# A change to a kernel

A Trainium2 kernel in Tile for eight cores. Each change is traced through the code before it is run; then its result is given, and at the end why.

## The reference

~~~python
import jax, jax.numpy as jnp
from jax import lax
import numpy as np
D_MODEL = 1024
BATCH = 1
SEQ = 2048
DEPTH = 1
CHUNK = 64
HEAD_DIM = 64
N_HEADS_SB = 4
N_HEADS_CH = 8
CONV_CH = 256
CONV_WIDTH = 3
N_PREV_CHUNKS = 8
BAND = (N_PREV_CHUNKS + 1) * CHUNK
REL_CLIP = 128
Q_BLOCK = 128
D_SB = N_HEADS_SB * HEAD_DIM
D_CH = N_HEADS_CH * HEAD_DIM
D_MIX = D_SB + D_CH + CONV_CH
D_IN = 3 * D_SB + 3 * D_CH + 3 * CONV_CH
N_OUT_GROUPS = D_MIX // HEAD_DIM
D_FF = ((8 * D_MODEL // 3 + 255) // 256) * 256
EPS = 1e-6
kernel_name = "hybrid_stickbreak_chunkattn_shortconv_block"
def rmsnorm(x, w):
    xf = x.astype(jnp.float32)
    y = xf * lax.rsqrt(jnp.mean(xf * xf, axis=-1, keepdims=True) + EPS)
    return (y * w.astype(jnp.float32)).astype(x.dtype)
def group_rmsnorm(y, w):
    b, s, _ = y.shape
    yg = y.astype(jnp.float32).reshape(b, s, N_OUT_GROUPS, HEAD_DIM)
    yg = yg * lax.rsqrt(jnp.mean(yg * yg, axis=-1, keepdims=True) + EPS)
    return (yg.reshape(b, s, D_MIX) * w.astype(jnp.float32)).astype(y.dtype)
def to_heads(t):
    b, s, _ = t.shape
    return t.reshape(b, s, -1, HEAD_DIM).transpose(0, 2, 1, 3)
def from_heads(t):
    b, h, s, d = t.shape
    return t.transpose(0, 2, 1, 3).reshape(b, s, h * d)
def stick_breaking_attention(q, k, v):
    b, h, s, d = q.shape
    n = s // Q_BLOCK
    qb = (q.astype(jnp.float32) * (d ** -0.5)).reshape(b, h, n, Q_BLOCK, d)
    kb = k.astype(jnp.float32).reshape(b, h, n, Q_BLOCK, d)
    vb = v.astype(jnp.float32).reshape(b, h, n, Q_BLOCK, d)
    idx = jnp.arange(Q_BLOCK)
    after_mat = (idx[:, None] > idx[None, :]).astype(jnp.float32)
    diag_mask = idx[None, :] < idx[:, None]
    out = jnp.zeros((b, h, n, Q_BLOCK, d), jnp.float32)
    carry = jnp.zeros((b, h, n, Q_BLOCK), jnp.float32)
    for o in range(n):
        z = jnp.einsum('bhnqd,bhnkd->bhnqk', qb[:, :, o:], kb[:, :, :n - o])
        log_rest = jax.nn.log_sigmoid(-z)
        if o == 0:
            log_rest = jnp.where(diag_mask, log_rest, 0.0)
        after = jnp.einsum('bhnqj,js->bhnqs', log_rest, after_mat) + carry[:, :, o:, :, None]
        w = jnp.exp(jax.nn.log_sigmoid(z) + after)
        if o == 0:
            w = jnp.where(diag_mask, w, 0.0)
        out = out.at[:, :, o:].add(jnp.einsum('bhnqk,bhnkd->bhnqd', w, vb[:, :, :n - o]))
        carry = carry.at[:, :, o:].add(jnp.sum(log_rest, axis=-1))
    return out.reshape(b, h, s, d).astype(v.dtype)
def chunked_relpos_attention(q, k, v, rel_bias):
    b, h, s, d = q.shape
    nc = s // CHUNK
    pad = N_PREV_CHUNKS * CHUNK
    qc = (q.astype(jnp.float32) * (d ** -0.5)).reshape(b, h, nc, CHUNK, d)
    kpad = jnp.pad(k, ((0, 0), (0, 0), (pad, 0), (0, 0))).reshape(b, h, nc + N_PREV_CHUNKS, CHUNK, d)
    vpad = jnp.pad(v, ((0, 0), (0, 0), (pad, 0), (0, 0))).reshape(b, h, nc + N_PREV_CHUNKS, CHUNK, d)
    band_idx = jnp.arange(nc)[:, None] + jnp.arange(N_PREV_CHUNKS + 1)[None, :]
    kb = kpad[:, :, band_idx].reshape(b, h, nc, BAND, d).astype(jnp.float32)
    vb = vpad[:, :, band_idx].reshape(b, h, nc, BAND, d).astype(jnp.float32)
    scores = jnp.einsum('bhcqd,bhckd->bhcqk', qc, kb)
    p = jnp.arange(CHUNK)[:, None]
    m = jnp.arange(BAND)[None, :]
    rel = jnp.clip(N_PREV_CHUNKS * CHUNK + p - m, -REL_CLIP, REL_CLIP) + REL_CLIP
    bias = rel_bias.astype(jnp.float32)[:, rel]
    valid = jnp.repeat(band_idx >= N_PREV_CHUNKS, CHUNK, axis=1)
    scores = jnp.where(valid[None, None, :, None, :], scores + bias[None, :, None], -jnp.inf)
    probs = jax.nn.softmax(scores, axis=-1)
    out = jnp.einsum('bhcqk,bhckd->bhcqd', probs, vb)
    return out.reshape(b, h, s, d).astype(v.dtype)
def short_conv_mixer(gate_b, gate_c, xc, conv_w):
    hc = gate_c * xc
    y = lax.conv_general_dilated(
        hc, conv_w[:, None, :].astype(hc.dtype), window_strides=(1,),
        padding=[(CONV_WIDTH - 1, 0)], dimension_numbers=('NWC', 'WIO', 'NWC'),
        feature_group_count=CONV_CH)
    return gate_b * y
def swiglu(x, w_gate, w_up, w_down):
    return (jax.nn.silu(x @ w_gate) * (x @ w_up)) @ w_down
def setup_float32(seed: int = 0) -> dict:
    key = jax.random.key(0)
    ks = jax.random.split(key, 14)
    f32 = jnp.float32
    def gain(k, n):
        return 1.0 + 0.02 * jax.random.normal(k, (DEPTH, n), f32)
    return {
        "x": jax.random.normal(ks[0], (BATCH, SEQ, D_MODEL), f32),
        "attn_norm_w": gain(ks[1], D_MODEL),
        "w_in": jax.random.normal(ks[2], (DEPTH, D_MODEL, D_IN), f32) * D_MODEL ** -0.5,
        "q_norm_w": gain(ks[3], HEAD_DIM),
        "k_norm_w": gain(ks[4], HEAD_DIM),
        "rel_bias": 0.1 * jax.random.normal(ks[5], (DEPTH, N_HEADS_CH, 2 * REL_CLIP + 1), f32),
        "conv_w": jax.random.normal(ks[6], (DEPTH, CONV_WIDTH, CONV_CH), f32) * CONV_WIDTH ** -0.5,
        "out_norm_w": gain(ks[7], D_MIX),
        "w_out": jax.random.normal(ks[8], (DEPTH, D_MIX, D_MODEL), f32) * D_MIX ** -0.5,
        "ffn_norm_w": gain(ks[9], D_MODEL),
        "w_gate": jax.random.normal(ks[10], (DEPTH, D_MODEL, D_FF), f32) * D_MODEL ** -0.5,
        "w_up": jax.random.normal(ks[11], (DEPTH, D_MODEL, D_FF), f32) * D_MODEL ** -0.5,
        "w_down": jax.random.normal(ks[12], (DEPTH, D_FF, D_MODEL), f32) * D_FF ** -0.5,
    }
def reference_float32(x, attn_norm_w, w_in, q_norm_w, k_norm_w, rel_bias, conv_w, out_norm_w,
              w_out, ffn_norm_w, w_gate, w_up, w_down):
    widths = [D_SB] * 3 + [D_CH] * 3 + [CONV_CH] * 3
    split_points = [int(v) for v in np.cumsum(widths)[:-1]]
    for l in range(DEPTH):
        h = rmsnorm(x, attn_norm_w[l])
        proj = h @ w_in[l]
        (q_a, k_a, v_a, q_b, k_b, v_b, g_b, g_c, x_c) = jnp.split(proj, split_points, axis=-1)
        y_sb = from_heads(stick_breaking_attention(to_heads(q_a), to_heads(k_a), to_heads(v_a)))
        qh = rmsnorm(to_heads(q_b), q_norm_w[l])
        kh = rmsnorm(to_heads(k_b), k_norm_w[l])
        y_ch = from_heads(chunked_relpos_attention(qh, kh, to_heads(v_b), rel_bias[l]))
        y_cv = short_conv_mixer(g_b, g_c, x_c, conv_w[l])
        y = group_rmsnorm(jnp.concatenate([y_sb, y_ch, y_cv], axis=-1), out_norm_w[l])
        x = x + y @ w_out[l]
        x = x + swiglu(rmsnorm(x, ffn_norm_w[l]), w_gate[l], w_up[l], w_down[l])
    return x
_drawn_inputs = setup_float32
def setup_float32(seed=0):
    import zlib
    import numpy as np
    out = dict(_drawn_inputs(seed))
    spreads = {}
    factors = {'q_norm_w': 4.525,
     'k_norm_w': 5.723,
     'out_norm_w': 3.726,
     'ffn_norm_w': 5.106,
     'rel_bias': 3.528}
    for name, (base, spread) in spreads.items():
        noise = np.random.default_rng([zlib.crc32(name.encode()), seed]).standard_normal(out[name].shape)
        drawn = base * np.exp(spread * noise) if base else spread * noise
        out[name] = __import__('jax').numpy.asarray(drawn.astype(out[name].dtype))
    for name, factor in factors.items():
        out[name] = (out[name] * factor).astype(out[name].dtype)
    return out
def setup_inputs():
    return {k: jnp.asarray(v).astype(jnp.bfloat16) for k, v in setup_float32(0).items()}
def reference(**inputs):
    out = reference_float32(**{k: v.astype(jnp.float32) for k, v in inputs.items()})
    return jax.tree.map(lambda v: v.astype(jnp.bfloat16), out)
~~~

## The kernel

This version passes the check below.

~~~python
from contextlib import ExitStack
import numpy as np
import concourse.bass as bass
import concourse.tile as tile
from concourse import mybir
from concourse.kernels.custom_comms.operand import get_peer_info
from concourse.libnrt import TRN2_NUM_CORES_PER_NODE, ArmIdentity
ARMS = [ArmIdentity(k, n=TRN2_NUM_CORES_PER_NODE) for k in range(TRN2_NUM_CORES_PER_NODE)]
AT = {a.logical: a.pa for a in ARMS}
BF = mybir.dt.bfloat16
FP = mybir.dt.float32
HF = mybir.dt.float16
AF = mybir.ActivationFunctionType
OP = mybir.AluOpType
AX = mybir.AxisListType
EPS = 1e-6
GROUPS = [list(range(8))]
NEG = -30000.0
def input_shard_spec():
    chip = ("core_a", "core_b", "hbm")
    return {"rel_bias": (None, chip, None), "x": (None, chip, None)}
def kernel(tc, ins, outs):
    nc = tc.nc
    out = outs[0]
    pidg = nc.gpsimd.partition_id()
    def dep(after, before):
        tc.add_manual_dep(
            after.ins, before.ins.name,
            mybir.DependencyInfo(mybir.DependencyClass.NoSync, mybir.DependencyReason.DATA),
            reason="order",
        )
    state = {"load": None, "phase": []}
    def act_phase(name):
        ld = nc.scalar.preload_act_table_set(name)
        for i in state["phase"]:
            dep(ld, i)
        state["load"] = ld
        state["phase"] = [ld]
    def act(*a, **k):
        i = nc.scalar.activation(*a, **k)
        dep(i, state["load"])
        state["phase"].append(i)
        return i
    with (
        tc.sbuf_pool(name="const", bufs=1) as cp,
        tc.sbuf_pool(name="wts", bufs=1) as wp,
        tc.sbuf_pool(name="act", bufs=1) as ap,
        tc.sbuf_pool(name="work", bufs=2) as kp,
        tc.tile_pool(name="dram", bufs=1, space=bass.MemoryType.DRAM) as dp,
        tc.psum_pool(name="ps", bufs=1) as pp,
        tc.manual_schedule(engines={mybir.EngineType.PE, mybir.EngineType.Activation, mybir.EngineType.DVE}),
    ):
        g = nc.gpsimd
        v = nc.vector
        mm = nc.tensor.matmul
        KQ, V0, VW = 384, 384, 132
        HAL = KQ + 2 * VW
        MSG = HAL + 4
        def et(name, dt=FP):
            return pp.tile([128, 512 if dt == FP else 1024], dt, name=name, tag="e", bufs=6)
        def ot(name):
            return pp.tile([128, 512], FP, name=name, tag="o", bufs=2)
        def rows(a):
            return a.rearrange("(r p) -> r p", p=128)
        onw = ins["out_norm_w"]
        prm0 = cp.tile([8, 128], BF, name="prm0")
        prq = cp.tile([1, 128], BF, name="prq")
        prm = cp.tile([32, 128], BF, name="prm")
        prh = cp.tile([1, 128], BF, name="prh")
        rbrow = cp.tile([1, 384], BF, name="rbrow")
        rbt = cp.tile([1, 384], BF, name="rbt")
        ident = cp.tile([128, 128], BF, name="ident")
        identh = cp.tile([128, 128], HF, name="identh")
        zer = cp.tile([128, 512], BF, name="zer")
        v.memset(zer[:], 0.0)
        v.memset(prm[:], 0.0)
        v.memset(rbt[:], 0.0)
        nc.scalar.dma_start(out=prm0[:], in_=rows(ins["attn_norm_w"][0, :]))
        nc.scalar.dma_start(out=prq[:, 0:64], in_=ins["q_norm_w"][0:1, :])
        nc.scalar.dma_start(out=prq[:, 64:128], in_=ins["k_norm_w"][0:1, :])
        act_phase("natural_log_exp_and_others")
        x = ins["x"]
        xr = ap.tile([128, 2, 1024], BF, name="xr")
        for t in range(2):
            nc.sync.dma_start(out=xr[:, t, :], in_=x[0, t * 128:(t + 1) * 128, :])
        table = np.zeros((8, 128, 16), np.float32)
        for c in range(8):
            if c < 7:
                table[c, :, 8 + c + 1] = 1.0
            table[c, :, 1] = float(c % 2)
            table[c, :, 2] = 1.0 - float(c % 2)
            table[c, :, 3] = float((c // 2) % 2)
            table[c, :, 4] = 1.0 - float((c // 2) % 2)
            for i in range(2):
                table[c, 64 + 2 * c + i, 5 + i] = -1.0
                table[c, 96 + 2 * c + i, 5 + i] = -1.0
        tab = nc.inline_tensor(table, name="core_table")
        ct = cp.tile([128, 16], FP, name="ct")
        g.memset(ident[:], 0.0)
        g.affine_select(out=ident[:], in_=ident[:], pattern=[[-1, 128]], compare_op=OP.not_equal, fill=1.0, base=0, channel_multiplier=1)
        v.tensor_copy(out=identh[:], in_=ident[:])
        g.dma_start(out=ct[:], in_=tab[bass.ds(pidg, 1), :, :].rearrange("c p n -> (c p) n"))
        g.dma_start(out=rbrow[0:1, 0:257], in_=ins["rel_bias"][0, 0:1, :])
        g.dma_start(out=prm[8:16, :], in_=rows(ins["ffn_norm_w"][0, :]))
        g.dma_start(out=prm[16:24, :], in_=rows(onw[0, :]))
        g.dma_start(out=prm[24:30, :], in_=ins["conv_w"][0].rearrange("w (r p) -> (w r) p", p=128))
        g.dma_start(out=prh[0:1, 0:64], in_=onw[0:1, bass.ds(pidg * 64 + 256, 64)])
        g.dma_start(out=prh[0:1, 64:128], in_=onw[0:1, bass.ds((pidg // 2) * 64, 64)])
        w_in = ins["w_in"][0].rearrange("(k p) n -> p k n", p=128)
        wi = {}
        def w8(shape, name):
            return wp.tile(shape, BF, name=name, tag="w8", bufs=9)
        def ldw(*parts):
            t = w8([128, 8, 512], "wi")
            o = 0
            for a, n in parts:
                nc.sync.dma_start(out=t[:, :, o:o + n], in_=w_in[:, :, a:a + n])
                for q in range(0, n, 64):
                    wi[a + q] = (t, o + q)
                o += n
        def wcol(k, c0, n):
            t, o = wi[c0]
            return t[:, k, o:o + n]
        ldw((0, 512))
        ldw((768, 256), (1280, 256))
        ldw((1024, 256), (1536, 256))
        ldw((1792, 512))
        ldw((512, 256), (2304, 256))
        ldw((2560, 512))
        anti = cp.tile([128, 128], BF, name="anti")
        blk = cp.tile([128, 128], BF, name="blk")
        wm65 = cp.tile([65, 128], BF, name="wm65")
        negT = cp.tile([128, 128], HF, name="negT")
        dmask = kp.tile([128, 128], FP, name="dmask", tag="b2", bufs=4)
        farm = cp.tile([128, 64], BF, name="farm")
        fark = cp.tile([128, 64], BF, name="fark")
        cw = cp.tile([128, 144], HF, name="cw")
        H = cp.tile([128, 256], BF, name="H")
        def sel(t, base, pat, cm, cmp, fill):
            g.affine_select(out=t[:], in_=t[:], pattern=pat, compare_op=cmp, fill=fill, base=base, channel_multiplier=cm)
        g.memset(anti[:], 0.0)
        sel(anti, -127, [[1, 128]], 1, OP.not_equal, 1.0)
        g.memset(negT[:], -1.0)
        sel(negT, 0, [[-1, 128]], 1, OP.is_ge, 0.0)
        g.memset(dmask[:], 1.0)
        sel(dmask, 0, [[1, 128]], -1, OP.is_gt, 0.0)
        srcA = ap.tile([128, 8, MSG], HF, name="srcA", tag="t8a", bufs=1)
        recvA = ap.tile([128, 8, MSG], HF, name="recvA", tag="t11", bufs=1)
        qa = ap.tile([128, 2048], HF, name="qa")
        ka = ap.tile([128, 2048], HF, name="ka")
        mp = ap.tile([128, 16, 65], BF, name="mp")
        mx = cp.tile([128, 16], FP, name="mx")
        mxd = cp.tile([128, 16], FP, name="mxd")
        g.memset(mp[:], 0.0)
        g.memset(wm65[0:64, :], 1.0 / 64)
        g.memset(wm65[64:65, :], EPS)
        g.memset(farm[0:64, :], 0.0)
        g.memset(farm[64:128, :], NEG)
        g.memset(fark[0:64, :], NEG)
        g.memset(fark[64:128, :], 0.0)
        g.memset(cw[:], 0.0)
        g.memset(cw[:, 64:80], 1.0)
        g.memset(cw[:, 96:112], 1.0)
        v.memset(blk[:], 0.0)
        v.memset(blk[0:64, 0:64], 1.0 / 64)
        v.memset(blk[64:128, 64:128], 1.0 / 64)
        v.memset(mx[:], 3.0e38)
        v.memset(srcA[64:128, :, 256:384], 0.0)
        for t in range(2):
            v.memset(srcA[:, :, V0 + t * VW + 64:V0 + t * VW + 65], 1.0)
            v.memset(srcA[:, :, V0 + t * VW + 129:V0 + t * VW + 132], 0.0)
        g.memset(qa[64:128, :], 0.0)
        g.memset(ka[64:128, :], 0.0)
        g.memset(ka[64:65, :], 1.0)
        cols = cp.tile([128, 40], FP, name="cols")
        nw = cp.tile([128, 8], FP, name="nw")
        pw = et("pw")
        def warm(n, cnt=512):
            for _ in range(n):
                mm(pw[:, 0:cnt], lhsT=zer[:, 0:128], rhs=zer[:, 0:cnt], start=True, stop=True)
        warm(12)
        xT = ap.tile([128, 8, 256], HF, name="xT", tag="t4a", bufs=1)
        def rms_rows(src, n, d, tag):
            junk = kp.tile([128, 1024], BF, name="junk", tag="b2", bufs=4)
            st = kp.tile([128, 4], FP, name="st" + tag, bufs=4)
            h = d // 2
            v.tensor_tensor_reduce(out=junk[0:n, h:d], in0=src[:, h:d], in1=src[:, h:d], scale=1.0 / d, scalar=EPS,
                                   op0=OP.mult, op1=OP.add, accum_out=st[0:n, 3:4])
            act(junk[0:n, 0:h], src[:, 0:h], AF.Square, accum_out=st[0:n, 0:1])
            act(st[0:n, 1:2], st[0:n, 0:1], AF.Ln, bias=st[0:n, 3:4], scale=1.0 / d)
            act(st[0:n, 2:3], st[0:n, 1:2], AF.Exp, scale=-0.5)
            return st[0:n, 2:3]
        def bcol(c0, n, m):
            return cols[:, c0:c0 + n].unsqueeze(2).to_broadcast([128, n, m])
        xss = []
        pt = et("pt", BF)
        nc.tensor.transpose(pt[:, 0:8], prm0[:, :], ident[0:8, 0:8])
        for t in range(2):
            r = rms_rows(xr[:, t, :], 128, 1024, "x")
            xs = kp.tile([128, 1024], HF, name="xs", tag="b2", bufs=4)
            v.tensor_scalar(out=xs[:], in0=xr[:, t, :], scalar1=r, scalar2=None, op0=OP.mult)
            xss.append(xs)
            if t == 0:
                v.tensor_copy(out=nw[:], in_=pt[:, 0:8])
        for t in range(2):
            px = et("px", HF)
            for k in range(8):
                nc.tensor.transpose(px[:, k * 128:(k + 1) * 128], xss[t][:, k * 128:(k + 1) * 128], identh[:])
            warm(3)
            nk = 5
            v.tensor_tensor(out=xT[:, 0:nk, t * 128:(t + 1) * 128], in0=px[:, 0:nk * 128].rearrange("p (k n) -> p k n", k=nk),
                            in1=nw[:, 0:nk].unsqueeze(2).to_broadcast([128, nk, 128]), op=OP.mult)
            for k in range(nk, 8):
                act(xT[:, k, t * 128:(t + 1) * 128], px[:, k * 128:(k + 1) * 128], AF.Copy, scale=nw[:, k:k + 1])
        def mm2(po_, lo, c0, c1):
            for k in range(8):
                for half_, cc_ in ((0, c0), (1, c1)):
                    mm(po_[half_ * 64:half_ * 64 + 64, lo:lo + 256], lhsT=wcol(k, cc_, 64), rhs=xT[:, k, 0:256], start=(k == 0), stop=(k == 7))
        def mm1(po_, lo, c0):
            for k in range(8):
                mm(po_[:, lo:lo + 256], lhsT=wcol(k, c0, 128), rhs=xT[:, k, 0:256], start=(k == 0), stop=(k == 7))
        sA5 = srcA[0:64].rearrange("p (i e u) c -> p i e u c", i=2, e=2)
        pk = et("pk")
        for i in range(2):
            mm1(pk, i * 256, 256 + 128 * i)
        for e in range(2):
            act(sA5[:, :, e, 0, 0:256], pk[e * 64:e * 64 + 64].rearrange("p (i c) -> p i c", i=2), AF.Copy)
        v.tensor_copy(out=sA5[:, :, :, 1, 0:256].rearrange("p i e c -> p (i e) c"), in_=sA5[:, :, :, 0, 0:256].rearrange("p i e c -> p (i e) c"))
        v.tensor_copy(out=srcA[64:128, :, 0:256].rearrange("p s (i c) -> p s i c", i=2),
                      in_=ct[64:128, 5:7].unsqueeze(1).unsqueeze(3).to_broadcast([64, 8, 2, 128]))
        pq = et("pq")
        for i in range(2):
            mm1(pq, i * 256, 128 * i)
        for e in range(2):
            dst = sA5[:, :, e, :, 256:384]
            src = pq[e * 64:e * 64 + 64].rearrange("p (i u c) -> p i u c", i=2, u=2)
            if e == 0:
                v.tensor_scalar(out=dst, in0=src, scalar1=0.125, scalar2=None, op0=OP.mult)
            else:
                act(dst, src, AF.Copy, scale=0.125)
        def exchange(recv, src, acquire=None):
            with tc.collective(replica_groups=GROUPS, shared_outs=[recv], sems=1) as cc:
                inc = cc.remote_dma_broadcast_einops(recv, src, remote_sem=cc.sems[0], rearrange="R p S c -> S p R c")
                cc.wait_inc(cc.sems[0], inc, acquire=[recv])
        exchange(recvA[:, :, 0:KQ], srcA[:, :, 0:KQ])
        ptq = et("ptq", BF)
        nc.tensor.transpose(ptq[:, 0:1], prq[:, :], ident[0:1, 0:1])
        wqk = cp.tile([128, 1], FP, name="wqk")
        v.tensor_scalar(out=wqk[0:64, :], in0=ptq[0:64, 0:1], scalar1=0.125, scalar2=None, op0=OP.mult)
        v.tensor_copy(out=wqk[64:128, :], in_=ptq[64:128, 0:1])
        srcB = ap.tile([128, 8, 256], HF, name="srcB", tag="t4b", bufs=1)
        recvB = ap.tile([128, 8, 256], HF, name="recvB")
        pend = []
        def qk_norm():
            pb_, sq_, p_ = pend.pop(0)
            pm = et("pm")
            mm(pm[:], lhsT=blk[:], rhs=sq_[:], start=True, stop=True)
            rs = kp.tile([128, 512], FP, name="rs", tag="rs", bufs=2)
            act(rs[:], pm[:], AF.Ln, bias=EPS)
            act(rs[:], rs[:], AF.Exp, scale=-0.5)
            v.scalar_tensor_tensor(out=srcB[:, p_ * 2:p_ * 2 + 2, :].rearrange("p s c -> p (s c)"), in0=pb_[:],
                                   scalar=wqk[:, 0:1], in1=rs[:], op0=OP.mult, op1=OP.mult)
        for piece in range(4):
            pb = et("pb")
            for s in range(2):
                S = piece * 2 + s
                mm2(pb, s * 256, 768 + 64 * S, 1280 + 64 * S)
            sq = kp.tile([128, 512], BF, name="sq", tag="P", bufs=5)
            act(sq[:], pb[:], AF.Square)
            if pend:
                qk_norm()
            pend.append((pb, sq, piece))
            if piece == 1:
                rbc = cp.tile([1, 1], FP, name="rbc")
                v.tensor_copy(out=rbc[:], in_=rbrow[0:1, 256:257])
                v.tensor_scalar(out=rbt[0:1, 0:257], in0=rbrow[0:1, 0:257], scalar1=rbc[:, 0:1], scalar2=None, op0=OP.subtract)
                rbd = dp.tile([1, 384], BF, name="rbd")
                nc.sync.dma_start(out=rbd[:], in_=rbt[:])
                rbv = rbd[:]
                nc.sync.dma_start(out=H[:], in_=bass.AP(rbv.tensor, rbv.offset + 1, [[1, 128], [1, 256]]))
        vt = [srcA[:, :, V0 + t * VW:V0 + (t + 1) * VW] for t in range(2)]
        pvc = []
        for t in range(2):
            pc_ = et("pvc")
            for k in range(8):
                mm(pc_[:], lhsT=xT[:, k, t * 128:(t + 1) * 128], rhs=wcol(k, 1792, 512), start=(k == 0), stop=(k == 7))
            pvc.append(pc_)
            if t == 0:
                qk_norm()
                exchange(recvB[:], srcB[:])
                act_phase("softplus")
                Me = cp.tile([128, 128], HF, name="Me")
                Mo = cp.tile([128, 128], HF, name="Mo")
                Ne = cp.tile([128, 128], BF, name="Ne")
                No = cp.tile([128, 128], BF, name="No")
                v.tensor_scalar(out=Me[:], in0=dmask[:], scalar1=ct[:, 2:3], scalar2=ct[:, 1:2], op0=OP.mult, op1=OP.add)
                v.tensor_scalar(out=Mo[:], in0=dmask[:], scalar1=ct[:, 1:2], scalar2=None, op0=OP.mult)
                v.tensor_scalar(out=Ne[:], in0=Me[:], scalar1=1.0, scalar2=-NEG, op0=OP.subtract, op1=OP.mult)
                v.tensor_scalar(out=No[:], in0=Mo[:], scalar1=1.0, scalar2=-NEG, op0=OP.subtract, op1=OP.mult)
                MM, NM = (Me, Mo), (Ne, No)
            v.tensor_copy(out=vt[t][:, :, 0:64], in_=pc_[:].rearrange("p (s d) -> p s d", s=8))
        sbs = ExitStack()
        sbp = sbs.enter_context(tc.sbuf_pool(name="sb", bufs=1))
        pC = [ot("pC") for b in range(2)]
        for b in range(2):
            mm(pC[b][:], lhsT=zer[:, 0:128], rhs=zer[:], start=True, stop=False)
        def kA(kb):
            return recvA[:, kb // 2, (kb % 2) * 128:(kb % 2) * 128 + 128]
        def qA(lo_j, hi_j):
            return recvA[:, lo_j:hi_j, 256:384]
        sp = {}
        cpend = []
        def carry():
            kb, lo_j, hi_j = cpend.pop(0)
            b = lo_j // 4
            mm(pC[b][:, (lo_j - 4 * b) * 128:(hi_j - 4 * b) * 128], lhsT=cw[:, 16 - kb:144 - kb], rhs=sp[kb][:, (lo_j - kb // 2) * 128:(hi_j - kb // 2) * 128],
               start=False, stop=(kb == 0))
        def sb1(kb, lo_j, hi_j):
            j0 = kb // 2
            n = (hi_j - lo_j) * 128
            pz = et("pz")
            mm(pz[:, 0:n], lhsT=kA(kb), rhs=qA(lo_j, hi_j), start=True, stop=True)
            if kb not in sp:
                sp[kb] = sbp.tile([128, (8 - j0) * 128], HF, name=f"sp{kb}")
            o = (lo_j - j0) * 128
            act(sp[kb][:, o:o + n], pz[:, 0:n], AF.Softplus)
            if lo_j == j0:
                g.tensor_tensor(out=sp[kb][:, 0:128], in0=sp[kb][:, 0:128], in1=MM[kb % 2][:], op=OP.mult)
            cpend.append((kb, lo_j, hi_j))
            if len(cpend) > 4:
                carry()
        pieces = []
        for kb in range(15, -1, -1):
            j0 = kb // 2
            if j0 < 4:
                pieces += [(kb, 4, 8), (kb, j0, 4)]
            else:
                pieces += [(kb, j0, 8)]
        def sbn(n):
            for _ in range(n):
                if pieces:
                    sb1(*pieces.pop(0))
        sbn(2)
        for t in range(2):
            pvs = et("pvs")
            for k in range(8):
                mm(pvs[:, 0:256], lhsT=xT[:, k, t * 128:(t + 1) * 128], rhs=wcol(k, 512, 256), start=(k == 0), stop=(k == 7))
            v.tensor_copy(out=vt[t][:, :, 65:129].rearrange("p (h u) d -> p h u d", u=2),
                          in_=pvs[:, 0:256].rearrange("p (h d) -> p h d", h=4).unsqueeze(2).to_broadcast([128, 4, 2, 64]))
            sbn(2)
        pth = et("pth", BF)
        nc.tensor.transpose(pth[:, 0:1], prh[:, :], ident[0:1, 0:1])
        ptc = et("ptc", BF)
        nc.tensor.transpose(ptc[:, 0:32], prm[:, :], ident[0:32, 0:32])
        v.tensor_copy(out=cols[:, 0:31], in_=ptc[:, 0:31])
        v.tensor_copy(out=cols[:, 31:32], in_=pth[:, 0:1])
        v.tensor_tensor(out=cols[0:64, 32:33], in0=cols[0:64, 31:32], in1=ct[0:64, 2:3], op=OP.mult)
        v.tensor_tensor(out=cols[0:64, 33:34], in0=cols[0:64, 31:32], in1=ct[0:64, 1:2], op=OP.mult)
        v.tensor_tensor(out=cols[64:128, 34:35], in0=cols[64:128, 31:32], in1=ct[64:128, 4:5], op=OP.mult)
        v.tensor_tensor(out=cols[64:128, 35:36], in0=cols[64:128, 31:32], in1=ct[64:128, 3:4], op=OP.mult)
        yc = ap.tile([128, 2, 256], BF, name="yc")
        sqc = kp.tile([128, 512], BF, name="sqc", tag="sqc", bufs=1)
        ycf = kp.tile([128, 512], FP, name="ycf", tag="ycf", bufs=1)
        hcs = {}
        def conv1(c):
            pg, px_ = et("pg"), et("pxc")
            for p_, c0 in ((pg, 2560), (px_, 2816)):
                for k in range(8):
                    mm(p_[:, 0:256], lhsT=wcol(k, c0 + c * 128, 128), rhs=xT[:, k, :], start=(k == 0), stop=(k == 7))
            gc = kp.tile([128, 256], FP, name="gc", tag="b2", bufs=4)
            act(gc[:], pg[:, 0:256], AF.Copy)
            hc = kp.tile([128, 258], FP, name="hc", tag="hc", bufs=2)
            v.tensor_tensor(out=hc[:, 2:258], in0=px_[:, 0:256], in1=gc[:], op=OP.mult)
            v.tensor_tensor(out=srcA[:, :, HAL + 2 * c:HAL + 2 * c + 2], in0=hc[:, 256:258].unsqueeze(1).to_broadcast([128, 8, 2]),
                            in1=ct[:, 8:16].unsqueeze(2).to_broadcast([128, 8, 2]), op=OP.mult)
            hcs[c] = hc
        def conv2(c):
            hc = hcs[c]
            pgb = et("pgb")
            for k in range(8):
                mm(pgb[:, 0:256], lhsT=wcol(k, 2304 + c * 128, 128), rhs=xT[:, k, :], start=(k == 0), stop=(k == 7))
            v.tensor_reduce(out=hc[:, 0:2], in_=recvA[:, :, HAL + 2 * c:HAL + 2 * c + 2].rearrange("p r c -> p c r"), axis=AX.X, op=OP.add)
            cv = kp.tile([128, 256], FP, name="cv", tag="cv", bufs=1)
            v.tensor_scalar(out=cv[:], in0=hc[:, 0:256], scalar1=cols[:, 24 + c:25 + c], scalar2=None, op0=OP.mult)
            v.scalar_tensor_tensor(out=cv[:], in0=hc[:, 1:257], scalar=cols[:, 26 + c:27 + c], in1=cv[:], op0=OP.mult, op1=OP.add)
            v.scalar_tensor_tensor(out=cv[:], in0=hc[:, 2:258], scalar=cols[:, 28 + c:29 + c], in1=cv[:], op0=OP.mult, op1=OP.add)
            hcs[c] = cv
            v.tensor_tensor(out=ycf[:, c * 256:(c + 1) * 256], in0=pgb[:, 0:256], in1=hcs[c][:], op=OP.mult)
            act(sqc[:, c * 256:(c + 1) * 256], ycf[:, c * 256:(c + 1) * 256], AF.Square)
        mrow = []
        dg = {}
        def rowneg():
            q0 = mrow.pop(0)
            pr = et("pr")
            for i in range(4):
                mm(pr[0:65, i * 128:(i + 1) * 128], lhsT=mp[:, q0 + i, :], rhs=ident[:], start=True, stop=True)
            v.tensor_copy(out=qa[64:65, q0 * 128:q0 * 128 + 512], in_=pr[64:65, :])
        def ch1(t):
            if t % 4 == 0:
                dg["d"] = et("pD")
            pD = dg["d"]
            d0 = (t % 4) * 128
            lo = max(0, t - 4)
            off = 4 - (t - lo)
            qt = qa[:, t * 128:(t + 1) * 128]
            if t > 0:
                pS = et("pS")
                mm(pS[:, off * 128:512], lhsT=qt, rhs=ka[:, lo * 128:t * 128], start=True, stop=False)
                if t >= 4:
                    mm(pS[:, 0:64], lhsT=ident[:], rhs=farm[:], start=False, stop=False)
                mm(pS[:, 384:512], lhsT=H[:, 128:256], rhs=anti[:], start=False, stop=True)
            mm(pD[:, d0:d0 + 128], lhsT=qt, rhs=ka[:, t * 128:(t + 1) * 128], start=True, stop=False)
            mm(pD[:, d0:d0 + 128], lhsT=H[:, 0:128], rhs=anti[:], start=False, stop=True)
            if t > 0:
                v.tensor_reduce(out=mx[:, t:t + 1], in_=pS[:, off * 128:512], axis=AX.X, op=OP.max, negate=True)
            if t % 4 == 3:
                q0 = t - 3
                v.tensor_reduce(out=mxd[:, q0:q0 + 4], in_=pD[:].rearrange("p (i c) -> p i c", i=4), axis=AX.X, op=OP.max, negate=True)
                v.tensor_tensor(out=mp[:, q0:q0 + 4, 64:65], in0=mx[:, q0:q0 + 4].unsqueeze(2), in1=mxd[:, q0:q0 + 4].unsqueeze(2), op=OP.min)
                mrow.append(q0)
            elif t % 4 == 1 and mrow:
                rowneg()
        v.memset(H[0:64, 0:64], NEG)
        v.tensor_copy(out=qa[0:64, :], in_=recvB[0:64, :, :].rearrange("p r c -> p (r c)"))
        v.tensor_copy(out=ka[0:64, :], in_=recvB[64:128, :, :].rearrange("p r c -> p (r c)"))
        conv1(0)
        sbn(1)
        conv1(1)
        exchange(recvA[:, :, V0:MSG], srcA[:, :, V0:MSG])
        sbn(1)
        extra = {5: lambda: conv2(0), 7: lambda: conv2(1)}
        for t in range(11):
            ch1(t)
            sbn(2)
            if t in extra:
                extra[t]()
        sbn(24)
        while cpend:
            carry()
        act_phase("natural_log_exp_and_others")
        wo = wp.tile([128, 8, 1024], BF, name="wo")
        g.tensor_copy(out=wo[:, :, 0:1], in_=recvB[:, :, 0:1])
        nc.sync.dma_start(out=wo[:], in_=ins["w_out"][0].rearrange("(r p) n -> p r n", p=128))
        wgv = ins["w_gate"][0].rearrange("(k p) n -> p k n", p=128)
        wuv = ins["w_up"][0].rearrange("(k p) n -> p k n", p=128)
        fw = []
        for f2 in range(11):
            t = w8([128, 8, 2, 256], "fw")
            if f2 < 9:
                g.tensor_copy(out=t[:, 0, :, 0:1], in_=recvB[:, 0:2, 0:1])
            nc.sync.dma_start(out=t[:, :, 0, :], in_=wgv[:, :, f2 * 256:(f2 + 1) * 256])
            nc.sync.dma_start(out=t[:, :, 1, :], in_=wuv[:, :, f2 * 256:(f2 + 1) * 256])
            fw.append(t)
        wdv = ins["w_down"][0].rearrange("(k p) n -> p k n", p=128)
        wd = []
        for a in range(0, 22, 4):
            n = min(4, 22 - a)
            t = w8([128, 4, 1024], "wd")
            nc.sync.dma_start(out=t[:, 0:n, :], in_=wdv[:, a:a + n, :])
            wd.append(t)
        def split(b):
            js = slice(b * 4, b * 4 + 4)
            tmp = kp.tile([128, 512], HF, name="ctmp", tag="P", bufs=5)
            act(tmp[96:112, :], pC[b][96:112, :], AF.Copy)
            v.tensor_copy(out=recvA[64:80, js, 256:384], in_=pC[b][64:80, :].rearrange("p (j c) -> p j c", j=4))
            v.tensor_tensor(out=recvA[96:112, js, 256:384], in0=pC[b][96:112, :].rearrange("p (j c) -> p j c", j=4),
                            in1=tmp[96:112, :].rearrange("p (j c) -> p j c", j=4), op=OP.subtract)
        srcC = ap.tile([128, 8, 256], BF, name="srcC", tag="t4a", bufs=1)
        recvC = ap.tile([128, 8, 256], BF, name="recvC")
        recvS = ap.tile([128, 8, 128], BF, name="recvS")
        srcS = ap.tile([128, 8, 128], BF, name="srcS")
        po = {}
        so = {}
        def chunk_item(gi, n_, kb, last):
            q0 = gi * 4
            t0, t1 = max(kb, q0), min(kb + 4, q0 + 3)
            n = (t1 - t0 + 1) * 128
            c0 = (t0 - q0) * 128
            def front():
                pT = et("pT")
                lst = [(0, n, ka[:, kb * 128:(kb + 1) * 128], qa[:, t0 * 128:t0 * 128 + n])]
                b1 = min(kb + 1, t1)
                if b1 >= t0:
                    nb = (b1 - t0 + 1) * 128
                    h0 = (t0 - kb) * 128
                    lst.append((0, nb, anti[:], H[:, h0:h0 + nb]))
                if kb + 4 <= t1:
                    f0 = (kb + 4 - t0) * 128 + 64
                    lst.append((f0, f0 + 64, ident[:], fark[:]))
                for i, (lo, hi, l, r) in enumerate(lst):
                    mm(pT[:, lo:hi], lhsT=l, rhs=r, start=(i == 0), stop=(i == len(lst) - 1))
                P = kp.tile([128, 512], HF, name="P", tag="P", bufs=5)
                act(P[:, 0:n], pT[:, 0:n], AF.Exp)
                return P
            def back(P):
                if n_ == 0:
                    po[gi] = et("po")
                mm(po[gi][0:65, c0:c0 + n], lhsT=recvA[:, kb // 2, V0 + (kb % 2) * VW:V0 + (kb % 2) * VW + 65], rhs=P[:, 0:n], start=(n_ == 0), stop=last)
                if last:
                    sqo = kp.tile([65, 512], BF, name="sqo", tag="sqo", bufs=2)
                    act(sqo[:], po[gi][0:65, :], AF.Square)
                    later.append([2, lambda: chunk_norm(gi, sqo)])
            return front, back
        def chunk_norm(gi, sqo):
            pmo = et("pmo")
            mm(pmo[:], lhsT=wm65[:], rhs=sqo[:], start=True, stop=True)
            rso = kp.tile([128, 512], FP, name="rso", tag="rs", bufs=2)
            act(rso[0:64, :], pmo[0:64, :], AF.Ln)
            act(rso[0:64, :], rso[0:64, :], AF.Exp, scale=-0.5)
            for e in range(2):
                v.scalar_tensor_tensor(out=srcC[e * 64:e * 64 + 64, gi * 2:gi * 2 + 2, :].rearrange("p s c -> p (s c)"), in0=po[gi][0:64, :],
                                       scalar=cols[0:64, 32 + e:33 + e], in1=rso[0:64, :], op0=OP.mult, op1=OP.mult)
            if gi == 3:
                exchange(recvC[:], srcC[:])
        def sb_item(kb, lo_j, hi_j):
            j0 = kb // 2
            ja = max(j0, lo_j)
            n = (hi_j - ja) * 128
            def front():
                pE = et("pE")
                mm(pE[:, 0:n], lhsT=kA(kb), rhs=qA(ja, hi_j), start=True, stop=False)
                if ja == j0:
                    mm(pE[:, 0:128], lhsT=ident[:], rhs=NM[kb % 2][:], start=False, stop=False)
                mm(pE[:, 0:n], lhsT=negT[:], rhs=sp[kb][:, (ja - j0) * 128:(hi_j - j0) * 128], start=False, stop=True)
                W = kp.tile([128, 512], HF, name="W", tag="P", bufs=5)
                act(W[:, 0:n], pE[:, 0:n], AF.Exp)
                return W
            def back(W):
                b = lo_j // 4
                if kb == 2 * hi_j - 1:
                    so[b] = ot("oS")
                    mm(so[b][:], lhsT=zer[:, 0:128], rhs=zer[:], start=True, stop=False)
                vb = V0 + (kb % 2) * VW + 1
                mm(so[b][:, (ja - lo_j) * 128:(hi_j - lo_j) * 128], lhsT=recvA[:, kb // 2, vb:vb + 128], rhs=W[:, 0:n], start=False, stop=(kb == 0))
                if kb == 0:
                    sqs = kp.tile([128, 512], BF, name="sqs", tag="sqo", bufs=2)
                    act(sqs[:], so[b][:], AF.Square)
                    later.append([2, lambda: sb_norm(b, sqs)])
            return front, back
        def sb_norm(b, sqs):
            pms = et("pms")
            mm(pms[:], lhsT=blk[:], rhs=sqs[:], start=True, stop=True)
            rss = kp.tile([128, 512], FP, name="rss", tag="rs", bufs=2)
            act(rss[64:128, :], pms[64:128, :], AF.Ln, bias=EPS)
            act(rss[64:128, :], rss[64:128, :], AF.Exp, scale=-0.5)
            for e in range(2):
                v.scalar_tensor_tensor(out=srcS[e * 64:e * 64 + 64, b * 4:b * 4 + 4].rearrange("p s c -> p (s c)"), in0=so[b][64:128, :],
                                       scalar=cols[64:128, 34 + e:35 + e], in1=rss[64:128, :], op0=OP.mult, op1=OP.mult)
        def conv_norm():
            pmc = et("pmc")
            mm(pmc[:], lhsT=blk[:], rhs=sqc[:], start=True, stop=True)
            rsc = kp.tile([128, 512], FP, name="rsc", tag="rs", bufs=2)
            act(rsc[:], pmc[:], AF.Ln, bias=EPS)
            act(rsc[:], rsc[:], AF.Exp, scale=-0.5)
            for c in range(2):
                v.scalar_tensor_tensor(out=yc[:, c, :], in0=ycf[:, c * 256:(c + 1) * 256], scalar=cols[:, 22 + c:23 + c],
                                       in1=rsc[:, c * 256:(c + 1) * 256], op0=OP.mult, op1=OP.mult)
        ci, s1, s0 = [], [], []
        for gi in range(4):
            q0 = gi * 4
            kbs = [q0] + [kb for kb in range(max(0, q0 - 4), q0 + 4) if kb != q0]
            for n_, kb in enumerate(kbs):
                ci.append(chunk_item(gi, n_, kb, n_ == len(kbs) - 1))
        for kb in range(15, -1, -1):
            s1.append(sb_item(kb, 4, 8))
        for kb in range(7, -1, -1):
            s0.append(sb_item(kb, 0, 4))
        items = ci[:12]
        for a, b in zip(ci[12:], s1):
            items += [a, b]
        items += s0
        later = [[1, lambda: ch1(11)], [2, lambda: ch1(12)], [3, lambda: split(1)], [4, lambda: ch1(13)], [5, lambda: split(0)],
                 [6, lambda: ch1(14)], [7, lambda: ch1(15)], [9, rowneg], [11, conv_norm]]
        live = []
        while mrow:
            rowneg()
        def step():
            for l in later:
                l[0] -= 1
            while later and later[0][0] <= 0:
                later.pop(0)[1]()
        for f, b in items:
            live.append((b, f()))
            if len(live) > 2:
                bb, w = live.pop(0)
                bb(w)
                step()
        for bb, w in live:
            bb(w)
        yC = ap.tile([128, 4, 256], BF, name="yC")
        rC = recvC[:].rearrange("p (i e) c -> p i e c", e=2)
        v.tensor_tensor(out=yC[:], in0=rC[:, :, 0, :], in1=rC[:, :, 1, :], op=OP.add)
        py = {}
        for t in range(2):
            tok = slice(t * 128, (t + 1) * 128)
            for b in range(2):
                py[t, b] = et("py")
            passes = [(yc[:, c, tok], wo[:, 6 + c, :]) for c in range(2)]
            passes += [(ident[:], xr[:, t, :])]
            passes += [(yC[:, i, tok], wo[:, 2 + i, :]) for i in range(4)]
            for i, (l, w) in enumerate(passes):
                for b in range(2):
                    mm(py[t, b][:], lhsT=l, rhs=w[:, b * 512:(b + 1) * 512], start=(i == 0), stop=False)
                if t == 0 and i == 2:
                    while later:
                        later.pop(0)[1]()
        exchange(recvS[:], srcS[:])
        yS = ap.tile([128, 2, 256], BF, name="yS")
        rS = recvS[:].rearrange("p (i e t) c -> p i e t c", i=2, e=2)
        v.tensor_tensor(out=yS[:].rearrange("p i (t c) -> p i t c", t=2), in0=rS[:, :, 0, :, :], in1=rS[:, :, 1, :, :], op=OP.add)
        sbs.close()
        ffs = ExitStack()
        fp = ffs.enter_context(tc.sbuf_pool(name="ffn", bufs=2, reuse_waits="tile"))
        x1 = ap.tile([128, 2, 1024], FP, name="x1", tag="t8a", bufs=1)
        hT = ap.tile([128, 2, 8, 128], BF, name="hT", tag="t4b", bufs=1)
        sts, hss = [], []
        pw = ot("pw2")
        def fnorm(t):
            st = sts[t]
            v.tensor_tensor(out=st[:, 2:3], in0=st[:, 0:1], in1=st[:, 1:2], op=OP.add)
            act(st[:, 2:3], st[:, 2:3], AF.Ln, bias=EPS, scale=1.0 / 1024)
            act(st[:, 3:4], st[:, 2:3], AF.Exp, scale=-0.5)
            hs = kp.tile([128, 1024], BF, name="hs", tag="b2", bufs=4)
            v.tensor_scalar(out=hs[:, 0:512], in0=py[t, 0][:], scalar1=st[:, 3:4], scalar2=None, op0=OP.mult)
            if t == 0:
                v.tensor_scalar(out=hs[:, 512:1024], in0=py[t, 1][:], scalar1=st[:, 3:4], scalar2=None, op0=OP.mult)
            else:
                act(hs[:, 512:1024], py[t, 1][:], AF.Copy, scale=st[:, 3:4])
            hss.append(hs)
        def ftrans(t):
            for b in range(2):
                phx = et("phx", BF)
                for k in range(4):
                    nc.tensor.transpose(phx[:, k * 128:(k + 1) * 128], hss[t][:, b * 512 + k * 128:b * 512 + (k + 1) * 128], ident[:])
                v.tensor_tensor(out=hT[:, t, b * 4:b * 4 + 4, :], in0=phx[:, 0:512].rearrange("p (k n) -> p k n", k=4),
                                in1=bcol(8 + b * 4, 4, 128), op=OP.mult)
        for t in range(2):
            tok = slice(t * 128, (t + 1) * 128)
            st = kp.tile([128, 4], FP, name="stf", bufs=2)
            sts.append(st)
            for b in range(2):
                for i in range(2):
                    mm(py[t, b][:], lhsT=yS[:, i, tok], rhs=wo[:, i, b * 512:(b + 1) * 512], start=False, stop=(i == 1))
                junk = kp.tile([128, 512], BF, name="junkf", tag="P", bufs=5)
                act(junk[:], py[t, b][:], AF.Square, accum_out=st[:, b:b + 1])
            if t == 0:
                fnorm(0)
        warm(5)
        ftrans(0)
        fnorm(1)
        warm(2)
        act_phase("silu_and_others")
        aT = ap.tile([128, 22, 256], BF, name="aT", tag="t11", bufs=1)
        pfs = {}
        NS = 2
        def gate_up(f, t=None):
            if f not in pfs:
                pfs[f] = ot("pf") if f < NS else et("pf")
            pf = pfs[f]
            for j in range(2):
                for k in range(8):
                    w = fw[f // 2][:, k, j, (f % 2) * 128:(f % 2) * 128 + 128]
                    if t is None:
                        mm(pf[:, j * 256:(j + 1) * 256], lhsT=w, rhs=hT[:, :, k, :], start=(k == 0), stop=(k == 7))
                    else:
                        mm(pf[:, j * 256 + t * 128:j * 256 + (t + 1) * 128], lhsT=w, rhs=hT[:, t, k, :], start=(k == 0), stop=(k == 7))
        def swish(f):
            sg = kp.tile([128, 256], FP, name="sg", tag="rs", bufs=2)
            act(sg[:], pfs[f][:, 0:256], AF.Silu)
            v.tensor_tensor(out=aT[:, f, :], in0=pfs[f][:, 256:512], in1=sg[:], op=OP.mult)
        NS = 2
        for f in range(NS):
            gate_up(f, 0)
        ftrans(1)
        for t in range(2):
            for b in range(2):
                v.tensor_copy(out=x1[:, t, b * 512:(b + 1) * 512], in_=py[t, b][:])
        for f in range(NS):
            gate_up(f, 1)
            swish(f)
        for f in range(NS, 22):
            gate_up(f)
            swish(f)
        ov = out[0].rearrange("(r t p) n -> t p r n", r=8, t=2)
        pieces = [(0, 0, 512), (0, 512, 512), (1, 0, 512), (1, 512, 384), (1, 896, 128)]
        evs = [w8([128, 8, n], "ev") for t, c, n in pieces[:3]]
        ev3 = fp.tile([128, 8, 384], BF, name="ev3", bufs=1)
        ev4 = fp.tile([128, 8, 128], BF, name="ev4", bufs=1)
        evs += [ev3, ev4]
        yos = []
        for t, c, n in pieces:
            pd = et("pd")
            for f in range(22):
                mm(pd[:, 0:n], lhsT=aT[:, f, t * 128:(t + 1) * 128], rhs=wd[f // 4][:, f % 4, c:c + n], start=(f == 0), stop=(f == 21))
            yo = kp.tile([128, n], BF, name="yo%d" % c, tag="P", bufs=5)
            v.tensor_tensor(out=yo[:], in0=pd[:, 0:n], in1=x1[:, t, c:c + n], op=OP.add)
            yos.append(yo)
        with tc.collective(replica_groups=GROUPS, shared_outs=[e[:] for e in evs], sems=5) as cc:
            for arm in tc.SwitchCoreId([mybir.EngineType.Pool, mybir.EngineType.SP], n=TRN2_NUM_CORES_PER_NODE):
                rank = arm.logical % 8
                base = arm.logical - rank
                if rank:
                    to = get_peer_info(arm.pa, AT[base])
                    for i, yo in enumerate(yos):
                        cc.remote_dma(evs[i][:, rank, :], yo[:], remote_sem=cc.sems[i], pid=to.peer_pid,
                                      routing_id=to.peer_routing_id, dma_engine_mask=to.peer_dma_mask)
                else:
                    cc.wait_entry_barrier(synchronizes=[e[:] for e in evs])
                    inc = sum(get_peer_info(AT[base + r], arm.pa).peer_dma_mask.bit_count() for r in range(1, 8))
                    for i, (t, c, n) in enumerate(pieces):
                        cc.wait_inc(cc.sems[i], inc, acquire=[evs[i][:]])
                        nc.sync.dma_start(out=ov[t, :, 0:1, c:c + n], in_=yos[i][:].unsqueeze(1))
                        nc.sync.dma_start(out=ov[t, :, 1:8, c:c + n], in_=evs[i][:, 1:8, :])
        ffs.close()
~~~

## The check

Each version is built for the chip and then run in the instruction-level simulator with its race detector on. The run must end, and the outputs must be finite and agree with the reference within bounds. A version can fail by a data race, a semaphore race, a deadlock, NaN or inf, wrong values, a read of memory that it has not written, or a refusal by the build. The simulator fills memory that was never written with NaN and refuses most reads of bytes that still belong to an earlier tile. Tile gives a tile its slot at its first write; tiles of one tag take their slots in the order in which the code first writes them, while other ready work may be reordered; a deadlock over slots is found when the kernel is built.

## Change 1, to the kernel above

~~~diff
--- before.py
+++ after.py
@@ -22,7 +22,6 @@
 def kernel(tc, ins, outs):
     nc = tc.nc
     out = outs[0]
-    pidg = nc.gpsimd.partition_id()
     def dep(after, before):
         tc.add_manual_dep(
             after.ins, before.ins.name,
@@ -72,17 +71,16 @@
         ident = cp.tile([128, 128], BF, name="ident")
         identh = cp.tile([128, 128], HF, name="identh")
         zer = cp.tile([128, 512], BF, name="zer")
+        g.memset(ident[:], 0.0)
+        g.affine_select(out=ident[:], in_=ident[:], pattern=[[-1, 128]], compare_op=OP.not_equal, fill=1.0, base=0, channel_multiplier=1)
         v.memset(zer[:], 0.0)
-        v.memset(prm[:], 0.0)
-        v.memset(rbt[:], 0.0)
-        nc.scalar.dma_start(out=prm0[:], in_=rows(ins["attn_norm_w"][0, :]))
-        nc.scalar.dma_start(out=prq[:, 0:64], in_=ins["q_norm_w"][0:1, :])
-        nc.scalar.dma_start(out=prq[:, 64:128], in_=ins["k_norm_w"][0:1, :])
         act_phase("natural_log_exp_and_others")
         x = ins["x"]
         xr = ap.tile([128, 2, 1024], BF, name="xr")
         for t in range(2):
             nc.sync.dma_start(out=xr[:, t, :], in_=x[0, t * 128:(t + 1) * 128, :])
+        nc.sync.dma_start(out=prm0[:], in_=rows(ins["attn_norm_w"][0, :]))
+        pidg = g.partition_id()
         table = np.zeros((8, 128, 16), np.float32)
         for c in range(8):
             if c < 7:
@@ -96,10 +94,10 @@
                 table[c, 96 + 2 * c + i, 5 + i] = -1.0
         tab = nc.inline_tensor(table, name="core_table")
         ct = cp.tile([128, 16], FP, name="ct")
-        g.memset(ident[:], 0.0)
-        g.affine_select(out=ident[:], in_=ident[:], pattern=[[-1, 128]], compare_op=OP.not_equal, fill=1.0, base=0, channel_multiplier=1)
         v.tensor_copy(out=identh[:], in_=ident[:])
         g.dma_start(out=ct[:], in_=tab[bass.ds(pidg, 1), :, :].rearrange("c p n -> (c p) n"))
+        g.dma_start(out=prq[:, 0:64], in_=ins["q_norm_w"][0:1, :])
+        g.dma_start(out=prq[:, 64:128], in_=ins["k_norm_w"][0:1, :])
         g.dma_start(out=rbrow[0:1, 0:257], in_=ins["rel_bias"][0, 0:1, :])
         g.dma_start(out=prm[8:16, :], in_=rows(ins["ffn_norm_w"][0, :]))
         g.dma_start(out=prm[16:24, :], in_=rows(onw[0, :]))
@@ -161,14 +159,6 @@
         g.memset(cw[:], 0.0)
         g.memset(cw[:, 64:80], 1.0)
         g.memset(cw[:, 96:112], 1.0)
-        v.memset(blk[:], 0.0)
-        v.memset(blk[0:64, 0:64], 1.0 / 64)
-        v.memset(blk[64:128, 64:128], 1.0 / 64)
-        v.memset(mx[:], 3.0e38)
-        v.memset(srcA[64:128, :, 256:384], 0.0)
-        for t in range(2):
-            v.memset(srcA[:, :, V0 + t * VW + 64:V0 + t * VW + 65], 1.0)
-            v.memset(srcA[:, :, V0 + t * VW + 129:V0 + t * VW + 132], 0.0)
         g.memset(qa[64:128, :], 0.0)
         g.memset(ka[64:128, :], 0.0)
         g.memset(ka[64:65, :], 1.0)
@@ -219,6 +209,16 @@
         def mm1(po_, lo, c0):
             for k in range(8):
                 mm(po_[:, lo:lo + 256], lhsT=wcol(k, c0, 128), rhs=xT[:, k, 0:256], start=(k == 0), stop=(k == 7))
+        v.memset(prm[:], 0.0)
+        v.memset(rbt[:], 0.0)
+        v.memset(blk[:], 0.0)
+        v.memset(blk[0:64, 0:64], 1.0 / 64)
+        v.memset(blk[64:128, 64:128], 1.0 / 64)
+        v.memset(mx[:], 3.0e38)
+        v.memset(srcA[64:128, :, 256:384], 0.0)
+        for t in range(2):
+            v.memset(srcA[:, :, V0 + t * VW + 64:V0 + t * VW + 65], 1.0)
+            v.memset(srcA[:, :, V0 + t * VW + 129:V0 + t * VW + 132], 0.0)
         sA5 = srcA[0:64].rearrange("p (i e u) c -> p i e u c", i=2, e=2)
         pk = et("pk")
         for i in range(2):
~~~

### Trace

1. The diff by hunk.
 - `pidg = nc.gpsimd.partition_id()` leaves the head of the kernel.
 - `ident` memset and `affine_select` move up; the `v.memset` of `prm` and `rbt` leave; the three scalar DMAs leave; `prm0` goes to the sync queue behind the two `xr` loads; `pidg = g.partition_id()` follows it.
 - The old `ident` pair is removed; the two `prq` loads join the gpsimd queue after `ct`.
 - Memsets of `blk`, `mx` and parts of `srcA` are removed from their place before `pw`.
 - All of those, plus `prm[:]` and `rbt[:]`, are written after `mm1`, just before `sA5`. No tag, shape or PSUM bank changes.

2. `pidg`: is it defined before its first read? It is assigned before `tab[bass.ds(pidg, 1), ...]`, and the two `prh` loads come later still. All three are `g.dma_start`, so the value stays on the engine that made it. Closed.

3. `ident`: it is written by `g.memset(ident[:], 0.0)` and the `affine_select` before `v.tensor_copy(out=identh[:], in_=ident[:])`. Both g instructions cover the same partitions, and the `affine_select` and the DVE copy each get a generated wait. Closed.

4. `prm0` and `prq`: who writes them before the first read? `prm0` is loaded whole by `nc.sync.dma_start(out=prm0[:], ...)` before `nc.tensor.transpose(pt[:, 0:8], prm0[:, :], ...)`. `prq` gets columns 0:64 and 64:128, the full row, before the `ptq` transpose. Neither load casts: the tiles are BF and the inputs bfloat16. Closed.

5. `blk`, `mx`, `srcA`: do readers come before the moved writes?
 - `blk` is first read in `qk_norm`, from the second trip (piece 1) of the `pb` loop, after the memsets.
 - `mx` is first written by a reduce in `ch1(1)`; column 0 keeps 3.0e38 and is read at `t = 3`.
 - `srcA[64:128, :, 256:384]` is zeroed before `exchange(recvA[:, :, 0:KQ], ...)`. The pq writes go to partitions 0:64 only, through `sA5`.
 - In the V area, t = 0 sets columns 448 and 513:516, and t = 1 sets 580 and 645:648; the later copies fill 0:64 and 65:129 of each slice, which are disjoint. Closed.

6. `rbt`: the memset now precedes `v.tensor_scalar(out=rbt[0:1, 0:257], ...)` in piece 1, on the same engine and in the same order as before. Columns 257:384 are zero when `rbd` is loaded. Only `rbrow`, not `rbt`, is the target of the early DMA. Closed.

7. `prm`: is anything written into it before the moved memset? Yes. In code order the writers are now:
 - `g.dma_start(out=prm[8:16, :], ...)`, ffn_norm_w;
 - `g.dma_start(out=prm[16:24, :], ...)`, out_norm_w;
 - `g.dma_start(out=prm[24:30, :], ...)`, conv_w;
 - then `v.memset(prm[:], 0.0)`, covering all 32 partitions and 128 columns.
 The overlap is a write after write, so Tile makes the memset wait for the DMAs. This gives no race and no cycle, since those DMAs wait on nothing from DVE. The final content is zero in every row, because no later line loads `prm` again.

8. The readers: `nc.tensor.transpose(ptc[:, 0:32], prm[:, :], ident[0:32, 0:32])` and `v.tensor_copy(out=cols[:, 0:31], in_=ptc[:, 0:31])` put zeros in columns 0 to 30. Column 31 comes from `prh`, which is intact, so columns 32 to 35 survive.
 - Columns 8..15 scale `hT` through `bcol(8 + b * 4, 4, 128)`: hT is zero, both halves of `pf` are zero, and Silu(0) times 0 leaves `aT` at zero. Each `pd` is zero and the output is `x1` alone.
 - Columns 24..29 make `cv` zero, and columns 22 and 23 make `yc` zero: the conv branch vanishes too.

9. Does NaN arise instead? With `ycf` zero, `pmc` is zero and `act(rsc[:], pmc[:], AF.Ln, bias=EPS)` takes the log of 1e-6, which is finite. `fnorm` also adds EPS. Values stay finite.

10. Is the difference large? The reference multiplies ffn_norm_w by 5.106, so the missing SwiGLU term is of substantial size over the whole output. No bound that means agreement could absorb it.

11. The new sync order puts only `prm0` behind `xr`, and no wait is removed without its producer. The forecast is a run that ends cleanly with finite values missing the whole feed-forward term and the conv branch: wrong on every schedule.

Verdict before the run: it gives wrong values (chance of passing: 2 in 100).

### Result

The version gave wrong values.

~~~text
AssertionError: relative error 9.837583e-01 > 2e-2
assert 0.9837583350504088 < 0.02
~~~

## Trying a fix

Step 7 found it and step 8 followed it: the relocated `v.memset(prm[:], 0.0)` erases loaded gains, giving relative error 9.837583e-01 against 2e-2. A repair can zero `prm` before its first load; directly there keeps it out of the kernel head.

~~~diff
--- before.py
+++ after.py
@@ -100,4 +100,5 @@
         g.dma_start(out=prq[:, 64:128], in_=ins["k_norm_w"][0:1, :])
         g.dma_start(out=rbrow[0:1, 0:257], in_=ins["rel_bias"][0, 0:1, :])
+        v.memset(prm[:], 0.0)
         g.dma_start(out=prm[8:16, :], in_=rows(ins["ffn_norm_w"][0, :]))
         g.dma_start(out=prm[16:24, :], in_=rows(onw[0, :]))
@@ -210,5 +211,4 @@
             for k in range(8):
                 mm(po_[:, lo:lo + 256], lhsT=wcol(k, c0, 128), rhs=xT[:, k, 0:256], start=(k == 0), stop=(k == 7))
-        v.memset(prm[:], 0.0)
         v.memset(rbt[:], 0.0)
         v.memset(blk[:], 0.0)
~~~

The three loads now come after the memset and overwrite rows 8 to 29, while rows 0 to 7 and 30 to 31 stay zero for the transpose. The loads wait for a DVE memset that stands behind the `identh` copy, whose producer on Pool was issued earlier, so no cycle arises. `rbt`, `blk`, `mx` and `srcA` are still written before use. No space changes; a second hidden fault looks unlikely. Chance of passing: 95 in 100.

The patched version passed the check.

The run confirms that zeroing `prm` ahead of its three loads restores agreement with the reference; the patched version was not run on a chip. The patch cures the fault and keeps the other moves of the change. It gives up part of one: the `prm` loads, and the Pool work behind them, now wait for a memset that follows the `identh` copy on DVE. Directly after the `zer` memset would also serve.

## Why change 1 failed

The rule is that Tile orders overlapping writes by code order: a full-tile memset written after partial loads waits for them and then erases them, with no race to report. It comes from the code and Tile's tracking of write after write. Before the change, the memset stood ahead of all three loads, so the same tracking made them land on top of the zeros.

A chip would be harmed too: the program itself orders the memset last, so it computes the same zeros (not run).

The trace in hindsight. Step 7 decided it, by listing the loads into `prm` ahead of the full memset and finding no reload; step 8 carried the zeros through `cols` to `hT` and `yc`. The first result agrees with steps 9 and 10: finite values, and an error beyond the bound. The patched version leaves the memsets of `rbt`, `blk`, `mx` and `srcA` in their late place and passes, which agrees with steps 5 and 6.

To carry over. When a full-tile memset is moved down, list every partial write to that tile, DMA loads on other queues included, and check that none whose data is read after the memset now precedes it in code: Tile will order the overwrite faithfully and report nothing.
